# A change to a kernel

A Trainium2 kernel in Tile for eight cores. Each change is traced through the code before it is run; then its result is given, and at the end why.

## The inputs

From the reference program:

~~~python
D_MODEL = 1024
BATCH = 1
SEQ = 128
DEPTH = 2
DEC_BATCH = 1
DEC_SEQ = 1024
PAST_LEN = 128
GRID_W = 64
N_MIXERS = 2
N_HYENA = (DEPTH + 1) // 2
N_ATTN = DEPTH // 2
N_HEADS = 8
HEAD_DIM = D_MODEL // (2 * N_HEADS)
V_DIM = 2 * HEAD_DIM
ROPE_THETA = 10000.0
ROT_FREQS = HEAD_DIM // 4
Q_BLOCK = 128
HYENA_ORDER = 2
SHORT_W = 3
EMB_BANDS = 16
EMB_DIM = 1 + 2 * EMB_BANDS
FILTER_HIDDEN = 64
DECAY_TARGET = 1e-2
DECAY_PCT_SHORT = 0.3
DECAY_PCT_LONG = 1.5
D_FF = 2816
EPS = 1e-6
kernel_name = "hyena_diffattn_prefix_dit_step"
_drawn_inputs = setup_float32
def setup_float32(seed: int = 0) -> dict:
    key = jax.random.key(0)
    ks = iter(jax.random.split(key, 40))
    D = D_MODEL
    def nrm(shape, s):
        return jax.random.normal(next(ks), shape, jnp.float32) * s
    return {
        "x_prompt": nrm((BATCH, SEQ, D), 1.0),
        "x_sample": nrm((DEC_BATCH, DEC_SEQ, D), 1.0),
        "cache_k": nrm((DEC_BATCH, N_ATTN, N_HEADS, PAST_LEN, V_DIM), 1.0),
        "cache_v": nrm((DEC_BATCH, N_ATTN, N_HEADS, PAST_LEN, V_DIM), 1.0),
        "c": nrm((DEC_BATCH, D), 1.0),
        "c_ctx": nrm((D,), 1.0),
        "w_ada": nrm((DEPTH, D, 6 * D), 0.5 * D ** -0.5),
        "b_ada": nrm((DEPTH, 6 * D), 0.01),
        "norm_w": 1.0 + nrm((DEPTH, 4, D), 0.05),
        "hy_w_in": nrm((N_HYENA, D, 3 * D), D ** -0.5),
        "hy_b_in": nrm((N_HYENA, 3 * D), 0.01),
        "hy_w_short": nrm((N_HYENA, SHORT_W, 3 * D), SHORT_W ** -0.5),
        "hy_b_short": nrm((N_HYENA, 3 * D), 0.01),
        "hy_f_w1": nrm((N_HYENA, EMB_DIM, FILTER_HIDDEN), EMB_DIM ** -0.5),
        "hy_f_b1": nrm((N_HYENA, FILTER_HIDDEN), 0.1),
        "hy_f_freq": 1.0 + nrm((N_HYENA, FILTER_HIDDEN), 0.05),
        "hy_f_w2": nrm((N_HYENA, FILTER_HIDDEN, FILTER_HIDDEN), FILTER_HIDDEN ** -0.5),
        "hy_f_b2": nrm((N_HYENA, FILTER_HIDDEN), 0.1),
        "hy_f_w3": nrm((N_HYENA, FILTER_HIDDEN, 2 * D), FILTER_HIDDEN ** -0.5),
        "hy_d_bias": nrm((N_HYENA, D), 0.5),
        "hy_w_out": nrm((N_HYENA, D, D), D ** -0.5),
        "hy_b_out": nrm((N_HYENA, D), 0.01),
        "at_w_qkv": nrm((N_ATTN, D, 3 * D), D ** -0.5),
        "at_w_out": nrm((N_ATTN, D, D), D ** -0.5),
        "at_lambda_q1": nrm((N_ATTN, HEAD_DIM), 0.1),
        "at_lambda_k1": nrm((N_ATTN, HEAD_DIM), 0.1),
        "at_lambda_q2": nrm((N_ATTN, HEAD_DIM), 0.1),
        "at_lambda_k2": nrm((N_ATTN, HEAD_DIM), 0.1),
        "at_subln": 1.0 + nrm((N_ATTN, V_DIM), 0.05),
        "ffn_w_up": nrm((DEPTH, D, 2 * D_FF), D ** -0.5),
        "ffn_w_dw": nrm((DEPTH, 3, 2 * D_FF), 3 ** -0.5),
        "ffn_b_dw": nrm((DEPTH, 2 * D_FF), 0.01),
        "ffn_w_down": nrm((DEPTH, D_FF, D), D_FF ** -0.5),
    }
def setup_float32(seed=0):
    import zlib
    import numpy as np
    out = dict(_drawn_inputs(seed))
    spreads = {}
    factors = {'cache_k': 2.743,
     'hy_b_in': 8.0,
     'hy_b_short': 7.797,
     'hy_f_freq': 3.536,
     'hy_b_out': 62.226,
     'at_lambda_q1': 8.0,
     'at_lambda_k1': 8.0,
     'at_subln': 17.127,
     'ffn_b_dw': 8.0}
    for name, (base, spread) in spreads.items():
        noise = np.random.default_rng([zlib.crc32(name.encode()), seed]).standard_normal(out[name].shape)
        drawn = base * np.exp(spread * noise) if base else spread * noise
        out[name] = __import__('jax').numpy.asarray(drawn.astype(out[name].dtype))
    for name, factor in factors.items():
        out[name] = (out[name] * factor).astype(out[name].dtype)
    return out
def setup_inputs():
    return {k: jnp.asarray(v).astype(jnp.bfloat16) for k, v in setup_float32(0).items()}
~~~

## The kernel

This version passes the check below. Parts that the changes do not touch are left out, as marked.

~~~python
import math
import numpy as np
import ml_dtypes
import concourse.bass as bass
from concourse import mybir
from contextlib import ExitStack
BF = mybir.dt.bfloat16
F32 = mybir.dt.float32
ALU = mybir.AluOpType
AF = mybir.ActivationFunctionType
AX = mybir.AxisListType
G8 = [list(range(8))]
ALL = ("core_a", "core_b", "hbm")
EPS = 1e-6
NCH = 352
JW = (128, 128, 96)
def input_shard_spec():
    return {
        "x_prompt": (None, ALL, None),
        "x_sample": (None, ALL, None),
        "cache_k": (None, None, ALL, None, None),
        "cache_v": (None, None, ALL, None, None),
        "hy_d_bias": (None, ALL),
    }
def _bf(a):
    return np.ascontiguousarray(np.asarray(a, np.float64).astype(np.float32).astype(ml_dtypes.bfloat16))
def _consts():
    c = {}
    def zt(L):
        t = np.linspace(0.0, 1.0, L)[:, None]
        w = 2.0 * math.pi * np.arange(L)[:, None] / L
        bands = np.linspace(1e-4, 15, 16)
        return np.concatenate([t, np.cos(bands * w), -np.sin(bands * w)], axis=-1)
    eo = np.concatenate([np.arange(0, 1024, 2), np.arange(1, 1024, 2)])
    z = np.zeros((33, 1280))
    z[:, 0:1152] = np.concatenate([zt(1024)[eo], zt(128)], 0).T
    zh = _bf(z)
    c["zT"] = np.ascontiguousarray(np.concatenate([zh, _bf(z - zh.astype(np.float64))], 0))
    mn = math.log(1e-2) / 1.5
    mx = math.log(1e-2) / 0.3
    deltas = np.abs(np.linspace(mn, mx, 1024))
    dec = lambda L: np.exp(-np.linspace(0.0, 1.0, L)[:, None] * deltas)
    c["decay"] = _bf(np.concatenate([dec(1024)[eo], dec(128)], 0))
    n = np.arange(512)
    alt = 1.0 - 2.0 * (n % 2)
    pe = (np.outer(n, n) % 1024) * (2 * math.pi / 1024)
    po = (np.outer(2 * n + 1, n) % 2048) * (2 * math.pi / 2048)
    sE, sO = np.sin(pe), np.sin(po)
    sE[:, 0] = alt
    sO[:, 0] = alt
    for k_, m in (("cE", np.cos(pe)), ("cO", np.cos(po)), ("cOT", np.cos(po).T), ("sE", sE), ("sO", sO), ("sET", sE.T), ("sOT", sO.T)):
        c[k_] = _bf(m)
    p = np.arange(128)
# ... lines 54 to 66 left out
    c["sc"] = sc
    r = np.repeat(np.arange(16), 64).astype(np.float64)
    ci = np.tile(np.arange(64), 16).astype(np.float64)
    inv = 10000.0 ** (-np.arange(16) / 16.0)
# ... lines 71 to 73 left out
    c["rope"] = _bf(np.concatenate([np.tile(cos.T, (2, 1)), np.tile(sin.T, (2, 1))], 1))
    R = np.zeros((128, 128))
# ... lines 76 to 80 left out
    c["misc"] = _bf(np.concatenate([np.eye(128), np.full((128, 128), 1.0 / 1024), np.full((128, 128), 1.0 / 128), R.T, np.ones((128, 128))], 1))
    return c
def kernel(tc, ins, outs):
    nc = tc.nc
    V, S, P, T, SP = nc.vector, nc.scalar, nc.gpsimd, nc.tensor, nc.sync
    lam_init = 0.8 - 0.6 * math.exp(-0.3)
    K = {k: nc.inline_tensor(v, name="cst_" + k) for k, v in _consts().items()}
    pid = nc.partition_id()
    es = ExitStack()
    pp = es.enter_context(tc.sbuf_pool(name="pers", bufs=1))
    big = es.enter_context(tc.psum_pool(name="big", bufs=2))
    sm = es.enter_context(tc.psum_pool(name="sm", bufs=2))
    def bigt():
        return big.tile([128, 1536], F32, name="bigp", tag="bigp")
    def smt(shape=(128, 512), dt=F32):
        return sm.tile(list(shape), dt, name="smp", tag="smp")
    pin = lambda x: (tc.keep_in_program_order(x), x)[1]
    def dep(d, on):
        tc.add_manual_dep(d.ins, on.ins.name, mybir.DependencyInfo(mybir.DependencyClass.Sync, mybir.DependencyReason.DATA), reason="load window")
        return d
    def after(d, on):
        tc.add_manual_dep(d.ins, on.ins.name, mybir.DependencyInfo(mybir.DependencyClass.NoSync, mybir.DependencyReason.DATA), reason="issue order")
        return d
    ep_ = tc.sbuf_pool(name="early", bufs=1, side="right")
    ep = ep_.__enter__()
    hy = tc.sbuf_pool(name="hy", bufs=1)
    hyp = hy.__enter__()
    vc = pp.tile([16, 128], BF, name="vc")
    misc = pp.tile([128, 640], BF, name="misc")
    ident, on1024, on128, RT, ones = (misc[:, i * 128:(i + 1) * 128] for i in range(5))
    epst = pp.tile([128, 1], F32, name="epst")
    V.memset(epst[:], EPS)
    dmy = pp.tile([128, 1], F32, name="dmy")
    va = pp.tile([128, 128], BF, name="va")
    V.memset(va[:], 0.0)
    wadaA = ep.tile([128, 8, 256], BF, name="wadaA")
    xr = ep.tile([128, 1024], BF, name="xr")
    xpr = ep.tile([16, 1024], BF, name="xpr")
    wada = lambda l: ins["w_ada"][l].rearrange("(k p) n -> p k n", p=128)
    S.dma_start(vc[0:8, :], ins["c"].rearrange("o (k p) -> (o k) p", p=128))
    S.dma_start(vc[8:16, :], ins["c_ctx"].rearrange("(k p) -> k p", p=128))
    SP.dma_start(misc[:], K["misc"][:, :])
    SP.dma_start(wadaA[:], wada(0)[:, :, bass.ds(pid * 256, 256)])
    S.dma_start(va[81:83, :], ins["b_ada"][0].rearrange("(j p) -> j p", p=128)[bass.ds(pid * 2, 2), :])
    S.dma_start(va[0:64, :], ins["norm_w"].rearrange("l j (m p) -> (l j m) p", p=128))
    SP.dma_start(xr[:], ins["x_sample"][0])
    SP.dma_start(xpr[:], ins["x_prompt"][0])
    w_in = hyp.tile([128, 8, 384], BF, name="w_in")
    load_w_in = lambda s: SP.dma_start(w_in[:, :, s * 128:(s + 1) * 128], ins["hy_w_in"][0].rearrange("(k p) n -> p k n", p=128)[:, :, bass.ds(pid * 128 + s * 1024, 128)])
    fw1 = ep.tile([66, 64], BF, name="fw1")
    wf2 = ep.tile([128, 128], BF, name="wf2")
    V.memset(wf2[:], 0.0)
    zT = ep.tile([66, 1280], BF, name="zT")
# ... lines 134 to 138 left out
    vd = pp.tile([8, 128], BF, name="vd")
# ... lines 140 to 143 left out
    vl = pp.tile([4, 64], BF, name="vl")
    vb_ = pp.tile([128, 128], BF, name="vb_")
    V.memset(vb_[:], 0.0)
    vb2 = pp.tile([10, 128], BF, name="vb2")
    P.dma_start(vb_[65:68, :], ins["hy_b_in"][0].rearrange("(s q) -> s q", s=3)[:, bass.ds(pid * 128, 128)])
    P.dma_start(vb_[68:77, :], ins["hy_w_short"][0].rearrange("t (s q) -> (t s) q", s=3)[:, bass.ds(pid * 128, 128)])
    P.dma_start(vb_[77:80, :], ins["hy_b_short"][0].rearrange("(s q) -> s q", s=3)[:, bass.ds(pid * 128, 128)])
    SP.dma_start(vb_[64:65, :], ins["hy_d_bias"][:, :])
    SP.dma_start(vb_[80:81, :], ins["at_subln"][:, :])
    dec = ep.tile([128, 9, 128], BF, name="dec")
    D = {n: hyp.tile([128, 4, 512], BF, name="d" + n) for n in ("cE", "cO", "sE", "sO", "cOT", "sET", "sOT")}
    dX = hyp.tile([128, 384], BF, name="dX")
    wadaB = ep.tile([128, 8, 512], BF, name="wadaB")
    wadaC = pp.tile([128, 8, 1024], BF, name="wadaC", tag="wo")[:, :, 0:768]
    w3 = ep.tile([128, 2, 128], BF, name="w3")
    scv = pp.tile([128, 6], F32, name="scv")
    bout = pp.tile([128, 1024], BF, name="bout")
    V.memset(bout[:], 0.0)
    vb = pp.tile([16, 352], BF, name="vb")
    wo = [None, None]
    wo[0] = pp.tile([128, 8, 1024], BF, name="wo", tag="wo")
    def load4(t, src):
        return [SP.dma_start(t[:, 2 * q:2 * q + 2], src.rearrange("(k p) n -> p k n", p=128)[:, 2 * q:2 * q + 2]) for q in range(4)]
    def loads_small(on):
        for h in range(2):
            tc.keep_in_program_order(P.dma_start(w3[64 * h:64 * h + 64], ins["hy_f_w3"][0].rearrange("j (s q) -> j s q", s=2)[:, :, bass.ds(pid * 128, 128)]))
    def loads_small2():
        tc.keep_in_program_order(P.dma_start(scv[:], K["sc"][:, :]))
        for i, n in enumerate(["at_lambda_q1", "at_lambda_q2", "at_lambda_k1", "at_lambda_k2"]):
            tc.keep_in_program_order(P.dma_start(vl[i:1 + i, :], ins[n][:, :]))
        tc.keep_in_program_order(P.dma_start(vb2[0:4, :], ins["b_ada"][0].rearrange("(j p) -> j p", p=128)[bass.ds(pid * 4 + 16, 4), :]))
        tc.keep_in_program_order(P.dma_start(vb2[4:10, :], ins["b_ada"][1].rearrange("(j p) -> j p", p=128)[bass.ds(pid * 6, 6), :]))
# ... lines 176 to 194 left out
    def load_up(l):
        t = pp.tile([128, 8, 704], BF, name="wup", tag="wup")
        ds = []
        for s in range(2):
            for q in range(2):
                ds.append(SP.dma_start(t[:, 4 * q:4 * q + 4, s * NCH:(s + 1) * NCH], ins["ffn_w_up"][l].rearrange("(k p) n -> p k n", p=128)[:, 4 * q:4 * q + 4, bass.ds(pid * NCH + s * 2816, NCH)]))
        return t, ds
    x32 = pp.tile([128, 8, 144], F32, name="x32")
    pin(S.activation(dmy[:], epst[:], AF.Silu))
    ps = smt((128, 16), BF)
    T.transpose(ps[:], vc[:], ident[0:16, 0:16])
    sc_bf = pp.tile([128, 2, 8], BF, name="sc_bf")
    S.activation(sc_bf[:].rearrange("p a b -> p (a b)"), ps[:], AF.Silu)
    VT = pp.tile([128, 128], F32, name="VT")
    ps = smt((128, 128), BF)
    T.transpose(ps[:], va[:], ident)
    V.tensor_copy(VT[:, 0:64], ps[:, 0:64])
    V.tensor_copy(VT[:, 81:83], ps[:, 81:83])
    rstd = pp.tile([128, 144], F32, name="rstd")
    sq = pp.tile([128, 8, 144], BF, name="sq")
    def late_vectors():
        ps = smt((128, 128), BF)
        T.transpose(ps[:], vb_[:], ident)
        after(V.tensor_copy(VT[:, 64:81], ps[:, 64:81]), lastmod[0])
    def stats(src_sq, eps_out, pinned=False):
        ps = smt((128, 144))
        for m in range(8):
            T.matmul(ps[:], on1024, src_sq[:, m, :], start=(m == 0), stop=(m == 7))
        act = S.activation(eps_out[:], ps[:], AF.Sqrt, bias=epst[:])
        rc = V.reciprocal(eps_out[:], eps_out[:])
        if pinned:
            pin(rc)
        return act
    def warm(n, rhs=None):
        ps = smt()
        rhs = misc[:, 0:512] if rhs is None else rhs
        for _ in range(n):
            tc.keep_in_program_order(T.matmul(ps[:, 0:rhs.shape[-1]], ident, rhs, start=True, stop=True))
    def table(f):
        tc.keep_in_program_order(S.activation(dmy[:], epst[:], f))
    mymod = pp.tile([128, 24], F32, name="mymod")
    modA = pp.tile([128, 8, 4], F32, name="modA")
    modB = pp.tile([128, 8, 20], F32, name="modB")
    def ada(parts, dst, between=None):
        n0 = parts[0][3]
        for w, nc_, row, col in parts:
# ... lines 241 to 244 left out
            last = V.tensor_tensor(mymod[:, col:col + 2 * nc_].rearrange("p (j s) -> p j s", s=2), ps[:].rearrange("p (j s) -> p j s", s=2),
                            VT[:, row:row + nc_].unsqueeze(2).to_broadcast([128, nc_, 2]), op=ALU.add)
        n = dst.shape[-1]
        with tc.collective(replica_groups=G8, shared_outs=[dst[:]], sems=1) as cc:
            (r,) = cc.sems
            cc.remote_dma_broadcast_einops(dst[:], mymod[:, n0:n0 + n], remote_sem=r, repeat="R p f -> S p R f")
            if between:
                between(last)
            cc.wait_inc(r, 16, acquire=[dst[:]])
    ada([(wadaA, 2, 81, 0)], modA, loads_small)
    table(AF.Sqrt)
    rs0 = pp.tile([128, 4], F32, name="rs0")
    hb_ = pp.tile([128, 8, 144], BF, name="hb_")
    xn = pp.tile([128, 8, 144], BF, name="xn")
    ysq = pp.tile([128, 8, 144], BF, name="ysq")
    flat = lambda t: t[:].rearrange("p a b -> p (a b)")[:, 0:1024]
    xrn = flat(xn)
    xpn = flat(ysq)[0:16]
# ... lines 263 to 270 left out
    def load_x32():
        for i in range(2):
            px = smt((128, 4, 144), BF)
            for m in range(4):
                after(T.transpose(px[:, m, 0:128], xr[:, (4 * i + m) * 128:(4 * i + m + 1) * 128], ident), lasth)
            for m in range(4):
                T.transpose(px[:, m, 128:144], xpr[:, (4 * i + m) * 128:(4 * i + m + 1) * 128], ident[0:16, 0:16])
            S.activation(x32[:, 4 * i:4 * i + 4], px[:], AF.Copy)
    AB = pp.tile([128, 2, 2, 3, 8, 2], F32, name="AB")
    modt = pp.tile([128, 2, 48, 2], F32, name="modt")
    def prep(l, hb, which, pinned=False):
        pin_ = pin if pinned else (lambda x: x)
        md = modt[:, l, hb * 24:hb * 24 + 24, :]
        nw = lambda j: VT[:, (l * 4 + hb * 2 + j) * 8:(l * 4 + hb * 2 + j) * 8 + 8].unsqueeze(2).to_broadcast([128, 8, 2])
        if which == 0:
            pin_(V.scalar_tensor_tensor(AB[:, l, hb, 0], md[:, 8:16], 1.0, nw(0), op0=ALU.add, op1=ALU.mult))
            pin_(V.tensor_copy(AB[:, l, hb, 1], md[:, 0:8]))
        else:
            V.tensor_tensor(AB[:, l, hb, 2], md[:, 16:24], nw(1), op=ALU.mult)
    hx = [pp.tile([128, 8, 2, 144], BF, name=f"hx{i}") for i in range(4)]
    hxk = lambda k: hx[k // 2][:, :, k % 2]
    lastmod = [None]
    def modulate_and_gather(l, hb, between=None):
        A, B = AB[:, l, hb, 0], AB[:, l, hb, 1]
        with tc.collective(replica_groups=G8, shared_outs=[h[:] for h in hx], sems=4) as cc:
            rs = cc.sems
            for i in range(4):
                mm = slice(2 * i, 2 * i + 2)
                if (l, hb) == (0, 0):
                    x_ = big.tile([128, 2, 144], BF, name="bigp", tag="bigp")
                    for k, m in enumerate(range(2 * i, 2 * i + 2)):
                        pin(T.transpose(x_[:, k, 0:128], xrn[:, m * 128:(m + 1) * 128], ident))
                    def xp_tr():
                        for k, m in enumerate(range(2 * i, 2 * i + 2)):
                            pin(T.transpose(x_[:, k, 128:144], xpn[:, m * 128:(m + 1) * 128], ident[0:16, 0:16]))
                    if i:
                        xp_tr()
                    warm((2, 1, 0, 0)[i])
                    x_ = x_[:]
                else:
                    x_ = xn[:, mm]
                    xn_ = pin(V.tensor_tensor(x_, x32[:, mm], rstd[:].unsqueeze(1).to_broadcast([128, 2, 144]), op=ALU.mult))
                    if i:
                        after(xn_, lastmod[0])
                xb_ = hb_[:, mm, 128:144]
                def xs_part():
                    for k, m in enumerate(range(2 * i, 2 * i + 2)):
                        lastmod[0] = pin(V.tensor_scalar(hb_[:, m, 0:128], x_[:, k, 0:128], A[:, m, 0:1], B[:, m, 0:1], op0=ALU.mult, op1=ALU.add))
                def xp_part():
                    pin(V.tensor_tensor(xb_, x_[:, :, 128:144], A[:, mm, 1].unsqueeze(2).to_broadcast([128, 2, 16]), op=ALU.mult))
                    pin(V.tensor_tensor(xb_, xb_, B[:, mm, 1].unsqueeze(2).to_broadcast([128, 2, 16]), op=ALU.add))
                if (l, hb, i) == (0, 0, 0):
                    xs_part()
                    pin(V.reciprocal(rs0[0:16, 1:2], rs0[0:16, 3:4]))
                    pin(V.tensor_scalar(xpn, xpr[:], rs0[0:16, 1:2], None, op0=ALU.mult))
                    xp_tr()
                    xp_part()
                else:
                    xp_part()
                    xs_part()
                if i >= 2 and (l, hb) != (0, 0):
                    warm(5, hb_[:, mm].rearrange("p k n -> p (k n)"))
                cc.remote_dma_broadcast_einops(hx[i][:].rearrange("p r k n -> p r (k n)"), hb_[:, mm].rearrange("p k n -> p (k n)"),
                                               remote_sem=rs[i], repeat="R p f -> S p R f")
            if between:
                between()
            for i in range(4):
                cc.wait_inc(rs[i], 16, acquire=[hx[i][:]])
    def hmm(ps, lhs, ks, start, stop):
        M = lhs(0).shape[-1]
        first = None
        for k in ks:
            h = hxk(k)
            st, sp_ = start and k == ks[0], stop and k == ks[-1]
            w = lhs(k)
            for q in range(2):
                mm_ = T.matmul(ps[0:M, 512 + q * 512:1024 + q * 512].rearrange("p (r n) -> p r n", n=128), w, h[:, 4 * q:4 * q + 4, 0:128], start=st, stop=sp_)
                first = first or mm_
            lastmm[0] = T.matmul(ps[0:M, 382:510].rearrange("p (r n) -> p r n", n=16), w, h[:, :, 128:144], start=st, stop=sp_)
        return first
    yg = hb_
    rstd2 = pp.tile([128, 144], F32, name="rstd2")
    def yview(y2):
        return [t[:].rearrange("p (b n) -> p b n", b=3)[:, 0:2, 0:288].rearrange("p b (i n) -> p b i n", n=144) for t in y2]
    def yslot(y2, m):
        o = ((m % 4) // 2) * 512 + (m % 2) * 144
        return y2[m // 4][:, o:o + 144]
    def post(l, hb, y2):
        Gt = AB[:, l, hb, 2]
        yv = yview(y2)
        for i in range(2):
            S.activation(ysq[:, 4 * i:4 * i + 4].rearrange("p (b i) n -> p b i n", b=2), yv[i], AF.Square)
        stats(ysq, rstd2)
        if (l, hb) != (1, 1):
            warm(14)
        for i in range(2):
            for c, (a, b) in enumerate(((0, 128), (128, 144))):
                V.tensor_tensor(yg[:, 4 * i:4 * i + 4, a:b].rearrange("p (b i) n -> p b i n", b=2), yv[i][:, :, :, a:b],
                                Gt[:, 4 * i:4 * i + 4, c].rearrange("p (b i) -> p b i", b=2).unsqueeze(3).to_broadcast([128, 2, 2, b - a]), op=ALU.mult)
        for i in range(2):
            mm = slice(4 * i, 4 * i + 4)
            V.tensor_tensor(yg[:, mm], yg[:, mm], rstd2[:].unsqueeze(1).to_broadcast([128, 4, 144]), op=ALU.mult)
            if (l, hb) == (1, 1):
                V.tensor_tensor(hb_[:, mm], x32[:, mm], yg[:, mm], op=ALU.add)
                continue
            V.tensor_tensor(x32[:, mm], x32[:, mm], yg[:, mm], op=ALU.add)
            S.activation(sq[:, mm], x32[:, mm], AF.Square)
    VD = pp.tile([128, 8], F32, name="VD")
    fb = pp.tile([128, 3], F32, name="fb")
    wf1 = ep.tile([66, 2, 128], BF, name="wf1")
    TP = 2 * math.pi
    argt = ep.tile([128, 640], F32, name="argt")
    redt = ep.tile([128, 640], F32, name="redt")
    MAGIC = 12582912.0
    TPM = -6.2831850
    midproj = [None, None]
    lastmm = [None]
    def filt_layer(mms, bcol):
        for a, b in ((0, 512), (512, 640)):
            ps = smt()
            for i, (w, x) in enumerate(mms):
                midproj[bcol - 1] = mm_ = T.matmul(ps[:, 0:b - a], w, x[:, a:b], start=(i == 0), stop=(i == 1))
                if bcol == 2:
                    after(midproj[1], lastmm[0])
                else:
                    pin(mm_)
            after(S.activation(argt[:, a:b], ps[:, 0:b - a], AF.Identity, bias=fb[:, bcol:bcol + 1], scale=fb[:, 0:1]), sqrt0)
    def filt_dve():
        after(V.tensor_scalar(redt[:], argt[:], MAGIC, None, op0=ALU.add), lastmod[0])
        V.scalar_tensor_tensor(redt[:], redt[:], MAGIC, argt[:], op0=ALU.subtract, op1=ALU.subtract)
    with tc.high_priority():
        V.memset(wf1[:], 0.0)
        for h in range(2):
            pin(V.tensor_copy(wf1[:, h, 64 * h:64 * h + 64], fw1[:]))
        pin(V.tensor_copy(vd[0:3, 64:128], vd[0:3, 0:64]))
        psv = smt((128, 8), BF)
        pin(T.transpose(psv[:, 0:3], vd[0:3, :], ident[0:3, 0:3]))
        pin(V.tensor_copy(VD[:, 0:3], psv[:, 0:3]))
        pin(V.tensor_scalar(fb[:, 0:1], VD[:, 1:2], 1.0 / TP, None, op0=ALU.mult))
        pin(V.tensor_tensor(fb[:, 1:2], VD[:, 0:1], fb[:, 0:1], op=ALU.mult))
        pin(V.tensor_tensor(fb[:, 2:3], VD[:, 2:3], fb[:, 0:1], op=ALU.mult))
        filt_layer([(wf1[:, h], zT[:, 640 * h:640 * h + 640]) for h in range(2)], 1)
        pin(V.reciprocal(rs0[:, 0:1], rs0[:, 2:3]))
        pin(V.tensor_scalar(xrn, xr[:], rs0[:, 0:1], None, op0=ALU.mult))
        pin(V.tensor_copy(modt[:, 0, 0:16].rearrange("p (r j) s -> p r (j s)", r=8), modA[:]))
        prep(0, 0, 0, True)
        modulate_and_gather(0, 0, loads_small2)
    filt_dve()
    hid = ep.tile([128, 640], F32, name="hid")
    hhi = ep.tile([128, 640], BF, name="hhi")
    hlo = ep.tile([128, 640], BF, name="hlo")
# ... lines 422 to 425 left out
    def uproj(i, behind):
        for c in range(2):
            first = hmm(psu[c], lambda k: w_in[:, k, (2 - c) * 128:(3 - c) * 128], [2 * i, 2 * i + 1], i == 0, i == 3)
            if c == 0 and behind:
                after(first, behind)
            if i == 0 and c == 1:
                loads_dft(first)
# ... lines 433 to 437 left out
    hidf = ep.tile([128, 640], BF, name="hidf")
    hidb = ep.tile([128, 640], BF, name="hidb")
# ... lines 440 to 445 left out
    w3c = ep.tile([128, 2, 256], BF, name="w3c")
# ... lines 447 to 449 left out
    hpm = ep.tile([128, 9, 2, 128], BF, name="hpm")
    for t0, n in ((0, 2), (2, 2), (4, 1), (5, 2), (7, 2)):
        ps = smt()
        for i in range(n):
            t = t0 + i
            h = t // 5
            o, pr = (t - 5 * h) * 128, slice(64 * h, 64 * h + 64)
            T.matmul(ps[:, i * 256:(i + 1) * 256], hidf[pr, o:o + 128], w3c[pr, 0, :], start=True, stop=False)
            lasth = T.matmul(ps[:, i * 256:(i + 1) * 256], hidb[pr, o:o + 128], w3c[pr, 1, :], start=False, stop=True)
        V.tensor_tensor(hpm[:, t0:t0 + n], ps[:, 0:n * 256].rearrange("p (t a n) -> p t a n", t=n, a=2),
                        dec[:, t0:t0 + n].unsqueeze(2).to_broadcast([128, n, 2, 128]), op=ALU.mult)
    def sconv(c, s, behind=None):
        ps = psu[c]
        xb = hyp.tile([128, 1154], BF, name="xb", tag="xb", bufs=2)
# ... lines 464 to 466 left out
        u = hyp.tile([128, 1154], BF, name="u", tag=f"u{s}")
        t = hyp.tile([128, 1154], BF, name="ut", tag="ut", bufs=3)
        if c < 2:
            S.activation(t[:], xb[:], AF.Copy, scale=VT[:, 68 + s:69 + s])
        else:
            f_ = V.tensor_scalar(t[:], xb[:], VT[:, 68 + s:69 + s], None, op0=ALU.mult)
        if behind:
            after(f_, behind)
        V.tensor_scalar(u[:], xb[:], VT[:, 71 + s:72 + s], VT[:, 77 + s:78 + s], op0=ALU.mult, op1=ALU.add)
        V.tensor_tensor(u[:, 1:1154], u[:, 1:1154], t[:, 0:1153], op=ALU.add)
        t = hyp.tile([128, 1154], BF, name="ut", tag="ut", bufs=3)
        if c < 2:
            S.activation(t[:], xb[:], AF.Copy, scale=VT[:, 74 + s:75 + s])
        else:
            V.tensor_scalar(t[:], xb[:], VT[:, 74 + s:75 + s], None, op0=ALU.mult)
        V.tensor_tensor(u[:, 0:1153], u[:, 0:1153], t[:, 1:1154], op=ALU.add)
        return u
    U = [sconv(0, 2), sconv(1, 1)]
    ddg = hyp.tile([128, 128], BF, name="ddg")
    uu = hyp.tile([128, 1154], BF, name="uu")
    V.tensor_tensor(uu[:], U[0][:], U[1][:], op=ALU.mult)
    load_x32()
    psu[2] = bigt()
    after(hmm(psu[2], lambda k: w_in[:, k, 0:128], list(range(8)), True, True), lasth)
    Cp, Spf, Mp = dX[:, 0:128], dX[:, 128:256], dX[:, 256:384]
    kA = hyp.tile([128, 9, 128], BF, name="kA")
    kB = hyp.tile([128, 9, 128], BF, name="kB")
    kA2 = hyp.tile([128, 1, 128], BF, name="kA2")
    ur = hyp.tile([128, 9, 128], BF, name="ur", tag="u2")
    us = hyp.tile([128, 9, 128], BF, name="us", tag="u1")
    re = hyp.tile([128, 9, 128], BF, name="re")
    qq = hyp.tile([128, 9, 128], BF, name="qq")
    t2 = hyp.tile([128, 9, 128], BF, name="t2", tag="ut", bufs=3)
    t3 = hyp.tile([128, 9, 128], BF, name="t3", tag="ut", bufs=3)
    ckt = hyp.tile([1, 2, 2, 128], BF, name="ckt")
    nyq = hyp.tile([1, 128], BF, name="nyq")
    cuk = hyp.tile([1, 2, 2, 128], BF, name="cuk")
    RQ = hyp.tile([128, 2, 2, 4, 128], BF, name="RQ")
    def dftg(flt, which, h):
        ps = smt()
# ... lines 507 to 513 left out
        e = hyp.tile([128, 2, 2, 128], BF, name="eo", tag="eo", bufs=4)
        pv_ = ps[:].rearrange("p (o j n) -> p o j n", o=2, j=2)
        if not flt:
            S.activation(e[:], pv_, AF.Copy)
            dst = (ur, us)[which]
        else:
            dst = (kA, kB)[which]
            if h == 0:
                S.activation(e[:, :, 0], pv_[:, :, 0], AF.Copy, scale=scv[:, which:which + 1])
                S.activation(e[:, :, 1], pv_[:, :, 1], AF.Copy, scale=2.0 / 2048)
                if which == 1:
                    S.activation(ckt[:, 0, 1], pv_[0:1, 1, 0], AF.Copy, scale=2.0 / 2048)
                    pc = smt()
                    for t in range(4):
                        T.matmul(pc[0:1, 0:128], D["sE"][:, t, 0:1], hpm[:, t, 0, :], start=(t == 0), stop=(t == 3))
                    T.matmul(pc[0:1, 128:256], Spf[:, 0:1], hpm[:, 8, 0, :], start=True, stop=True)
                    S.activation(ckt[:, 0, 0], pc[0:1, 0:128], AF.Copy, scale=2.0 / 2048)
                    S.activation(nyq[:], pc[0:1, 128:256], AF.Copy, scale=1.0 / 256)
                    for o in range(2):
                        V.tensor_copy(ckt[:, 1, o], ckt[:, 0, 1 - o])
            else:
                S.activation(e[:], pv_, AF.Copy, scale=2.0 / 2048)
        V.tensor_tensor(dst[:, 4 * h:4 * h + 2], e[:, 0], e[:, 1], op=ALU.add)
        V.tensor_tensor(dst[:, 4 * h + 2:4 * h + 4], e[:, which], e[:, 1 - which], op=ALU.subtract)
        return e
    def products(a, b, which):
        if which == 0:
            V.tensor_tensor(re[:, a:b], ur[:, a:b], kA[:, a:b], op=ALU.mult)
            V.tensor_tensor(t3[:, a:b], ur[:, a:b], kB[:, a:b], op=ALU.mult)
            return
        V.tensor_tensor(t2[:, a:b], us[:, a:b], kB[:, a:b], op=ALU.mult)
        V.tensor_tensor(qq[:, a:b], us[:, a:b], kA2[:] if a == 8 else kA[:, a:b], op=ALU.mult)
        V.tensor_tensor(re[:, a:b], re[:, a:b], t2[:, a:b], op=ALU.subtract)
        V.tensor_tensor(qq[:, a:b], qq[:, a:b], t3[:, a:b], op=ALU.add)
    dftg(1, 0, 0)
    dftg(1, 0, 1)
    un = hyp.tile([128, 9, 128], BF, name="un", tag="un")
    ps = smt((128, 8, 128), BF)
# ... lines 552 to 555 left out
    ps = smt((128, 128), BF)
# ... lines 557 to 566 left out
    ps = smt()
# ... lines 568 to 589 left out
    ps = smt((128, 16), BF)
# ... lines 591 to 594 left out
    ps = smt((128, 8), BF)
    T.transpose(ps[0:64, 0:4], vl[:], ident[0:4, 0:4])
    V.tensor_copy(VD[0:64, 3:7], ps[0:64, 0:4])
    lamt = pp.tile([64, 2], F32, name="lamt")
    V.tensor_tensor(lamt[:], VD[0:64, 3:5], VD[0:64, 5:7], op=ALU.mult)
    on32 = pp.tile([64, 128], F32, name="on32")
    V.memset(on32[:], 1.0)
    ps = smt((128, 2))
    T.matmul(ps[:], on32[:], lamt[:], start=True, stop=True)
    lame = pp.tile([128, 3], F32, name="lame")
# ... lines 605 to 607 left out
    subw = pp.tile([128, 1], F32, name="subw")
# ... lines 609 to 617 left out
    def load_down(l, js):
        if wdn[l] is None:
            wdn[l] = dnp.tile([128, 8, 3, 1024], BF, name="wdn", tag="wdn")
        t = wdn[l]
        v = ins["ffn_w_down"][l].rearrange("(s c) n -> c s n", s=8)
        ds = []
        for j in js:
            for q in range(4):
                ds.append(SP.dma_start(t[0:JW[j], 2 * q:2 * q + 2, j, :], v[j * 128:j * 128 + JW[j], 2 * q:2 * q + 2, :]))
        return ds
    a2i = [pp.tile([128, 8, 144], BF, name=f"a2i{j}") for j in range(3)]
    a2o = [pp.tile([128, 8, 144], BF, name=f"a2o{j}") for j in range(3)]
    V.memset(a2i[2][96:128], 0.0)
    def a2a(cc, sem, j):
        cc.remote_dma_broadcast_einops(a2o[j][:], a2i[j][:], remote_sem=sem, rearrange="R p S f -> S p R f")
    with tc.collective(replica_groups=G8, shared_outs=[a2o[0][:]], sems=1) as cc:
        ps = bigt()
# ... lines 635 to 651 left out
        a2a(cc, cc.sems[0], 0)
        cc.wait_inc(cc.sems[0], 16, acquire=[a2o[0][:]])
    hy.__exit__(None, None, None)
    ffp = es.enter_context(tc.sbuf_pool(name="ff", bufs=1, reuse_waits="tile"))
    def out_proj(w, bias, on_start=None):
        warm(7)
        y2 = [bigt(), bigt()]
        for m in range(8):
            for k in range(8):
                mm_ = T.matmul(yslot(y2, m), w[:, k, m * 128:(m + 1) * 128], a2o[0][:, k, :], start=(k == 0), stop=(k == 7 and bias is None))
                if on_start and (m, k) == (0, 0):
                    on_start(mm_)
            if bias is not None:
                T.matmul(yslot(y2, m), bias[:, m * 128:(m + 1) * 128], ones[:, 0:72].unsqueeze(1).to_broadcast([128, 2, 72]), start=False, stop=True)
        return y2
# ... lines 667 to 670 left out
    modulate_and_gather(0, 1)
    atp = es.enter_context(tc.sbuf_pool(name="at", bufs=1, reuse_waits="tile"))
    wq = atp.tile([128, 8, 384], BF, name="wq")
    rope = atp.tile([128, 2, 1024], BF, name="rope")
    ckr = atp.tile([128, 128], BF, name="ckr")
    Vn = atp.tile([128, 10, 128], BF, name="Vn")
    def loads_attention(on):
        for d in load_down(0, (1, 2)):
            dep(d, on)
        wo[1] = pp.tile([128, 8, 1024], BF, name="wo", tag="wo")
# ... lines 681 to 690 left out
    def loads_ffn1(on):
        wup[1], ds = load_up(1)
        for d in ds + load_down(1, (0, 1, 2)):
            dep(d, on)
    def ffn(l, on_start=None):
        w = wup[l]
        with tc.collective(replica_groups=G8, shared_outs=[t[:] for t in a2o], sems=3) as cc:
            for j in range(3):
                M = JW[j]
                pg, pv = bigt(), bigt()
                lg = lambda k: w[:, k, j * 128:j * 128 + M]
                lv = lambda k: w[:, k, NCH + j * 128:NCH + j * 128 + M]
                if j == 0:
                    for i in range(4):
                        first = hmm(pg, lg, [2 * i, 2 * i + 1], i == 0, i == 3)
                        if on_start and i == 0:
                            on_start(first)
                        hmm(pv, lv, [2 * i, 2 * i + 1], i == 0, i == 3)
                else:
                    hmm(pg, lg, list(range(8)), True, True)
                    hmm(pv, lv, list(range(8)), True, True)
                cv = []
                for hf, ps in ((0, pg), (1, pv)):
                    c = lambda tap: VB[0:M, j, l * 8 + tap * 2 + hf:l * 8 + tap * 2 + hf + 1]
                    xb = ffp.tile([128, 1154], BF, name="xcv", tag=f"xcv{hf}")
                    P.memset(xb[0:M, 128:130], 0.0)
                    S.activation(xb[0:M, 130:1154], ps[0:M, 512:1536], AF.Copy)
                    S.activation(xb[0:M, 0:128], ps[0:M, 382:510], AF.Copy)
                    b = ffp.tile([128, 1154], BF, name="cvb", tag=f"cvb{hf}")
                    t = ffp.tile([128, 1154], BF, name="cvt", tag="cvt", bufs=3)
                    V.tensor_scalar(t[0:M], xb[0:M], c(0), None, op0=ALU.mult)
                    V.tensor_scalar(b[0:M], xb[0:M], c(1), c(3), op0=ALU.mult, op1=ALU.add)
                    V.tensor_tensor(b[0:M, 1:1154], b[0:M, 1:1154], t[0:M, 0:1153], op=ALU.add)
                    t = ffp.tile([128, 1154], BF, name="cvt", tag="cvt", bufs=3)
                    V.tensor_scalar(t[0:M], xb[0:M], c(2), None, op0=ALU.mult)
                    V.tensor_tensor(b[0:M, 0:1153], b[0:M, 0:1153], t[0:M, 1:1154], op=ALU.add)
                    cv.append(b)
                sg = ffp.tile([128, 1154], BF, name="sg", tag="cvt", bufs=3)
                S.activation(sg[0:M], cv[0][0:M], AF.Silu)
                V.tensor_tensor(a2i[j][0:M, :, 128:144], sg[0:M, 0:128].rearrange("p (r n) -> p r n", n=16), cv[1][0:M, 0:128].rearrange("p (r n) -> p r n", n=16), op=ALU.mult)
                V.tensor_tensor(a2i[j][0:M, :, 0:128], sg[0:M, 130:1154].rearrange("p (r n) -> p r n", n=128), cv[1][0:M, 130:1154].rearrange("p (r n) -> p r n", n=128), op=ALU.mult)
                a2a(cc, cc.sems[j], j)
                if j == 2:
                    table(AF.Sqrt)
            for j in range(3):
                cc.wait_inc(cc.sems[j], 16, acquire=[a2o[j][:]])
        y2 = [bigt(), bigt()]
        for j in range(3):
            for s, m in ([(s, m) for s in range(8) for m in range(8)] if j < 2 else [(s, m) for m in range(8) for s in range(8)]):
                    T.matmul(yslot(y2, m), wdn[l][0:JW[j], s, j, m * 128:(m + 1) * 128], a2o[j][0:JW[j], s, :], start=(j == 0 and s == 0 and m % 2 == 0), stop=(j == 2 and s == 7), skip_group_check=True)
        return y2
    VB = pp.tile([128, 3, 16], F32, name="VB")
    for j in range(3):
        ps = smt((128, 16), BF)
# ... lines 745 to 752 left out
    kT = atp.tile([128, 1280], BF, name="kT")
    qT = atp.tile([128, 1152], BF, name="qT")
    ps = smt((128, 128), BF)
    T.transpose(ps[:], ckr[:], ident)
    V.tensor_copy(kT[:, 0:128], ps[:])
    pk, pq = bigt(), bigt()
    for i in range(4):
        first = hmm(pk, lambda k: wq[:, k, 128:256], [2 * i, 2 * i + 1], i == 0, i == 3)
        if i == 0:
            loads_ffn1(first)
        hmm(pq, lambda k: wq[:, k, 0:128], [2 * i, 2 * i + 1], i == 0, i == 3)
    kvn = atp.tile([128, 256], BF, name="kvn")
    for g in range(2):
        ps = smt()
        for i in range(4):
            r = g * 4 + i
            for k in range(8):
                T.matmul(ps[:, i * 128:(i + 1) * 128], hxk(k)[:, r, 0:128], wq[:, k, 256:384], start=(k == 0), stop=(k == 7))
        S.activation(Vn[:, 1 + g * 4:5 + g * 4, :], ps[:].rearrange("p (a n) -> p a n", n=128), AF.Copy)
    for ps, dst, o, op_ in ((pk, kT, 128, 1152), (pq, qT, 0, 1024)):
        raw = atp.tile([128, 1024], BF, name="raw", tag="raw", bufs=2)
        sc_ = 1.0 if dst is kT else -0.125
        S.activation(raw[:], ps[:, 512:1536], AF.Copy, scale=sc_)
        S.activation(dst[:, op_:op_ + 128], ps[:, 382:510], AF.Copy, scale=sc_)
        t1 = atp.tile([128, 1024], BF, name="rt1", tag="rt1")
        V.tensor_tensor(t1[:], raw[:], rope[:, 0, :], op=ALU.mult)
        for q in range(2):
            p2 = smt()
            T.matmul(p2[:], RT, raw[:, q * 512:(q + 1) * 512], start=True, stop=True)
            t2_ = atp.tile([128, 512], BF, name="rt2", tag="rt2", bufs=2)
            V.tensor_tensor(t2_[:], p2[:], rope[:, 1, q * 512:(q + 1) * 512], op=ALU.mult)
            V.tensor_tensor(dst[:, o + q * 512:o + (q + 1) * 512], t1[:, q * 512:(q + 1) * 512], t2_[:], op=ALU.add)
    ps = smt()
    for k in range(8):
        T.matmul(ps[:, 0:128].rearrange("p (r n) -> p r n", n=16), wq[:, k, 256:384], hxk(k)[:, :, 128:144], start=(k == 0), stop=(k == 7))
    vxT = atp.tile([128, 128], BF, name="vxT")
    S.activation(vxT[:], ps[:, 0:128], AF.Copy)
    ps = smt((128, 128), BF)
    T.transpose(ps[:], vxT[:], ident)
    V.tensor_copy(kvn[:, 128:256], ps[:])
    V.tensor_copy(Vn[:, 9, :], kvn[:, 128:256])
    ps = smt((128, 128), BF)
    T.transpose(ps[:], kT[:, 1152:1280], ident)
    V.tensor_copy(kvn[:, 0:128], ps[:])
    kva = atp.tile([128, 8, 256], BF, name="kva", tag="rope")
    with tc.collective(replica_groups=G8, shared_outs=[kva[:]], sems=1) as cc:
        cc.remote_dma_broadcast_einops(kva[:], kvn[:], remote_sem=cc.sems[0], repeat="R p f -> S p R f")
        cc.wait_inc(cc.sems[0], 16, acquire=[kva[:]])
    SP.dma_start(outs[2][0, 0].rearrange("h p d -> p h d"), kva[:, :, 0:128])
    SP.dma_start(outs[3][0, 0].rearrange("h p d -> p h d"), kva[:, :, 128:256])
    sums = atp.tile([128, 9, 2], F32, name="sums")
    ssq = atp.tile([128, 9], F32, name="ssq")
    onat = atp.tile([128, 9, 128], BF, name="onat")
    pts, cds, PTs = {}, {}, {}
    def score(i, s):
        qcols, kcols, nk = blocks[i][0:3]
        ps = bigt()
# ... lines 810 to 812 left out
        st = atp.tile([128, 1], F32, name="st", tag="st", bufs=4)
        pin(V.tensor_reduce(st[:], ps[:, 0:nk], axis=AX.X, op=ALU.min))
        def finish():
            p = atp.tile([128, 1152], BF, name="pt", tag="pt", bufs=4)
            pts[i, s] = p
            pin(S.activation(p[:, 0:nk], ps[:, 0:nk], AF.Exp, bias=st[:], scale=-1.0, accum_out=sums[:, i, s:s + 1]))
        return finish
    def coef(i):
        c = atp.tile([128, 2], F32, name="cr", tag="cr", bufs=2)
        pin(V.reciprocal(c[:, 0:1], sums[:, i, 1:2]))
        pin(V.tensor_scalar(c[:, 1:2], c[:, 0:1], sums[:, i, 0:1], lame[:, 2:3], op0=ALU.mult, op1=ALU.mult))
        cds[i] = atp.tile([128, 128], BF, name="dg", tag="dg", bufs=2)
        pin(V.tensor_scalar(cds[i][:], ident, c[:, 1:2], None, op0=ALU.mult))
    def combine(i, g):
        nb = blocks[i][4]
        if g >= nb:
            return
        if g == 0:
            PTs[i] = atp.tile([128, 9, 128], BF, name="PT", tag="PT", bufs=2)
        n = min(4, nb - g)
        ps = smt()
        for h, w in ((0, ident), (1, cds[i][:])):
            for k in range(n):
                pin(T.matmul(ps[:, k * 128:(k + 1) * 128], pts[i, h][:, (g + k) * 128:(g + k + 1) * 128], w, start=(h == 0 and k == 0), stop=(h == 1), skip_group_check=True))
        src = ps[:, 0:n * 128].rearrange("p (a n) -> p a n", n=128)
        if g != 4:
            pin(S.activation(PTs[i][:, g:g + n], src, AF.Copy))
        else:
            pin(V.tensor_copy(PTs[i][:, g:g + n], src))
    def busy(ps, n):
        for _ in range(n):
            pin(T.matmul(ps[:, 128:512], ident, misc[:, 0:384], start=True, stop=True, skip_group_check=True))
    def pv(i):
        v0, nb = blocks[i][3:5]
        ps = smt()
        for kb in range(nb):
            pin(T.matmul(ps[:, 0:128], PTs[i][:, kb, :], Vn[:, v0 + kb, :], start=(kb == 0), stop=(kb == nb - 1)))
        busy(ps, 3)
        return lambda: pin(V.tensor_copy(onat[:, i], ps[:, 0:128]))
    def osum(i):
        osq = atp.tile([128, 128], BF, name="osq", tag="osq", bufs=2)
        pin(S.activation(osq[:], onat[:, i], AF.Square, accum_out=ssq[:, i:i + 1]))
    def subln(i0, i1, out):
        n = i1 - i0
        w = atp.tile([128, 3, 9], F32, name="slw", tag="slw", bufs=3)
        r1, v_, g_ = (w[:, j, 0:n] for j in range(3))
        V.reciprocal(r1, sums[:, i0:i1, 0])
        V.tensor_tensor(v_, r1, r1, op=ALU.mult)
        V.tensor_tensor(v_, v_, ssq[:, i0:i1], op=ALU.mult)
        pin(S.activation(v_, v_, AF.Sqrt, bias=epst[:], scale=1.0 / 128))
        V.reciprocal(g_, v_)
        V.tensor_tensor(g_, g_, r1, op=ALU.mult)
        for a in range(0, n, 4):
            m = min(4, n - a)
            ps = smt()
            for k in range(m):
                d = atp.tile([128, 128], BF, name="dg3", tag="dg3", bufs=4)
                V.tensor_scalar(d[:], ident, g_[:, a + k:a + k + 1], None, op0=ALU.mult)
                T.matmul(ps[:, k * 128:(k + 1) * 128], onat[:, i0 + a + k], d[:], start=(k == 0), stop=True, skip_group_check=True)
            S.activation(out(i0 + a, m), ps[:, 0:m * 128].rearrange("p (r n) -> p r n", n=16 if i0 + a == 0 else 128), AF.Copy, scale=subw[:])
    def osl(i, m):
        return a2i[0][:, :, 128:144] if i == 0 else a2i[0][:, i - 1:i - 1 + m, 0:128]
    with tc.collective(replica_groups=G8, shared_outs=[a2o[0][:]], sems=1) as cc:
        blocks = [(1024, 1152, 128, 9, 1)] + [(q * 128, 0, 1152, 0, 9) for q in range(8)]
        score(0, 0)()
        score(0, 1)()
        e1 = score(1, 0)
        for i in range(9):
            cp = None
            if i < 8:
                e1()
            if i >= 1:
                cp = pv(i - 1)
            coef(i)
            if cp:
                cp()
            if i < 8:
                e2 = score(i + 1, 1)
            else:
                table(AF.Sqrt)
            combine(i, 0)
            if i < 8:
                e2()
            combine(i, 4)
            if i < 7:
                e1 = score(i + 2, 0)
            combine(i, 8)
            if i >= 1:
                osum(i - 1)
        subln(0, 1, osl)
        subln(1, 7, osl)
        pv(8)()
        osum(8)
        subln(7, 9, osl)
        a2a(cc, cc.sems[0], 0)
        cc.wait_inc(cc.sems[0], 16, acquire=[a2o[0][:]])
    post(1, 0, out_proj(wo[1], None))
    stats(sq, rstd)
    table(AF.Silu)
    warm(10)
    modulate_and_gather(1, 1)
    post(1, 1, ffn(1))
    xo = atp.tile([128, 1024], BF, name="xo", tag="raw", bufs=2)
    xpo = atp.tile([16, 1024], BF, name="xpo", tag="rt1")
    ps = smt((128, 8, 128), BF)
    for m in range(8):
        T.transpose(ps[:, m, :], hb_[:, m, 0:128], ident)
    V.tensor_copy(xo[:].rearrange("p (m n) -> p m n", m=8), ps[:])
    ps = smt((16, 8, 128), BF)
    for m in range(8):
        T.transpose(ps[:, m, :], hb_[:, m, 128:144], ident)
    V.tensor_copy(xpo[:].rearrange("p (m n) -> p m n", m=8), ps[:])
    xpa = atp.tile([16, 4, 8, 256], BF, name="xpa", tag="PT2")
    xa = [h[:].rearrange("p r k n -> p r (k n)")[:, :, 0:256] for h in hx]
    with tc.collective(replica_groups=G8, shared_outs=[h[:] for h in hx] + [xpa[:]], sems=8) as cc:
        for i in range(4):
            cs = slice(256 * i, 256 * i + 256)
            cc.remote_dma_broadcast_einops(xa[i], xo[:, cs], remote_sem=cc.sems[2 * i], repeat="R p f -> S p R f")
            cc.remote_dma_broadcast_einops(xpa[:, i], xpo[:, cs], remote_sem=cc.sems[2 * i + 1], repeat="R p f -> S p R f")
        for i in range(4):
            cc.wait_inc(cc.sems[2 * i], 16, acquire=[hx[i][:]])
            cc.wait_inc(cc.sems[2 * i + 1], 16, acquire=[xpa[:, i]])
    for i in range(4):
        cs = slice(256 * i, 256 * i + 256)
        SP.dma_start(outs[1][0].rearrange("(r p) n -> p r n", p=128)[:, :, cs], xa[i])
        S.dma_start(outs[0][0].rearrange("(r p) n -> p r n", p=16)[:, :, cs], xpa[:, i])
    es.close()
~~~

## The check

Each version is built for the chip and then run in the instruction-level simulator with its race detector on. The run must end, and the outputs must be finite and agree with the reference within bounds. A version can fail by a data race, a semaphore race, a deadlock, NaN or inf, wrong values, a read of memory that it has not written, or a refusal by the build. The simulator fills memory that was never written with NaN and refuses most reads of bytes that still belong to an earlier tile. Tile gives a tile its slot at its first write; tiles of one tag take their slots in the order in which the code first writes them, while other ready work may be reordered; a deadlock over slots is found when the kernel is built. The race detector takes semaphore waits and drains, with what follows from them, as order. Queue order serves between TensorE's matmuls and transposes, except in the row-tile case below; on another engine it does not order a compute instruction's write after an earlier compute instruction's read, whatever the distance. It also counts as data races, when nothing orders them, two engines on one PSUM bank and 32-partition quadrant, reads included; two matmuls from different row tiles of one tiling mode into one bank and quadrant; and two Pool instructions in which different Q7 cores both read or both write the same 16 partitions, the cores being counted from each operand's start partition. A wait on an engine's compute instruction covers its earlier compute instructions. Most reads of SBUF or PSUM bytes last written under another tensor's name are refused, padding included.

## Change 1, to the kernel above

~~~diff
--- before.py
+++ after.py
@@ -3,6 +3,7 @@
 import ml_dtypes
 import concourse.bass as bass
 from concourse import mybir
+from concourse.libnrt import PhysicalAddress, get_dma_mask_from_physical, logical_to_physical_core_id
 from contextlib import ExitStack
 BF = mybir.dt.bfloat16
 F32 = mybir.dt.float32
@@ -367,12 +368,11 @@
             for c, (a, b) in enumerate(((0, 128), (128, 144))):
                 V.tensor_tensor(yg[:, 4 * i:4 * i + 4, a:b].rearrange("p (b i) n -> p b i n", b=2), yv[i][:, :, :, a:b],
                                 Gt[:, 4 * i:4 * i + 4, c].rearrange("p (b i) -> p b i", b=2).unsqueeze(3).to_broadcast([128, 2, 2, b - a]), op=ALU.mult)
+        if (l, hb) == (1, 1):
+            return
         for i in range(2):
             mm = slice(4 * i, 4 * i + 4)
             V.tensor_tensor(yg[:, mm], yg[:, mm], rstd2[:].unsqueeze(1).to_broadcast([128, 4, 144]), op=ALU.mult)
-            if (l, hb) == (1, 1):
-                V.tensor_tensor(hb_[:, mm], x32[:, mm], yg[:, mm], op=ALU.add)
-                continue
             V.tensor_tensor(x32[:, mm], x32[:, mm], yg[:, mm], op=ALU.add)
             S.activation(sq[:, mm], x32[:, mm], AF.Square)
     VD = pp.tile([128, 8], F32, name="VD")
@@ -914,26 +914,39 @@
     post(1, 1, ffn(1))
     xo = atp.tile([128, 1024], BF, name="xo", tag="raw", bufs=2)
     xpo = atp.tile([16, 1024], BF, name="xpo", tag="rt1")
-    ps = smt((128, 8, 128), BF)
-    for m in range(8):
-        T.transpose(ps[:, m, :], hb_[:, m, 0:128], ident)
-    V.tensor_copy(xo[:].rearrange("p (m n) -> p m n", m=8), ps[:])
-    ps = smt((16, 8, 128), BF)
-    for m in range(8):
-        T.transpose(ps[:, m, :], hb_[:, m, 128:144], ident)
-    V.tensor_copy(xpo[:].rearrange("p (m n) -> p m n", m=8), ps[:])
-    xpa = atp.tile([16, 4, 8, 256], BF, name="xpa", tag="PT2")
-    xa = [h[:].rearrange("p r k n -> p r (k n)")[:, :, 0:256] for h in hx]
-    with tc.collective(replica_groups=G8, shared_outs=[h[:] for h in hx] + [xpa[:]], sems=8) as cc:
-        for i in range(4):
-            cs = slice(256 * i, 256 * i + 256)
-            cc.remote_dma_broadcast_einops(xa[i], xo[:, cs], remote_sem=cc.sems[2 * i], repeat="R p f -> S p R f")
-            cc.remote_dma_broadcast_einops(xpa[:, i], xpo[:, cs], remote_sem=cc.sems[2 * i + 1], repeat="R p f -> S p R f")
-        for i in range(4):
-            cc.wait_inc(cc.sems[2 * i], 16, acquire=[hx[i][:]])
-            cc.wait_inc(cc.sems[2 * i + 1], 16, acquire=[xpa[:, i]])
-    for i in range(4):
-        cs = slice(256 * i, 256 * i + 256)
-        SP.dma_start(outs[1][0].rearrange("(r p) n -> p r n", p=128)[:, :, cs], xa[i])
-        S.dma_start(outs[0][0].rearrange("(r p) n -> p r n", p=16)[:, :, cs], xpa[:, i])
+    psx = big.tile([16, 8, 128], BF, name="bigp", tag="bigp")
+    for c in range(4):
+        mm = slice(2 * c, 2 * c + 2)
+        pin(V.tensor_tensor(yg[:, mm], yg[:, mm], rstd2[:].unsqueeze(1).to_broadcast([128, 2, 144]), op=ALU.mult))
+        pin(V.tensor_tensor(hb_[:, mm], x32[:, mm], yg[:, mm], op=ALU.add))
+        po = smt((128, 2, 128), BF)
+        for m in range(2):
+            pin(T.transpose(po[:, m, :], hb_[:, 2 * c + m, 0:128], ident))
+        for m in range(2):
+            pin(T.transpose(psx[:, 2 * c + m, :], hb_[:, 2 * c + m, 128:144], ident))
+        pin(S.activation(xo[:, 256 * c:256 * c + 256].rearrange("p (m n) -> p m n", m=2), po[:], AF.Copy))
+    pin(V.tensor_copy(xpo[:].rearrange("p (m n) -> p m n", m=8), psx[:]))
+    xpa = wo[1][0:16]
+    flx = [h[:].rearrange("p r k n -> p (r k n)") for h in hx]
+    NE = 8
+    with tc.collective(replica_groups=G8, shared_outs=[h[:] for h in hx] + [wo[1][:]], sems=5) as cc:
+        for arm in tc.SwitchCoreId([mybir.EngineType.Pool]):
+            rank = arm.logical % 8
+            me = logical_to_physical_core_id(arm.logical, arm.node_id_4)
+            to = logical_to_physical_core_id(arm.logical - rank, arm.node_id_4)
+            pa = PhysicalAddress.from_phys(to, node_id=arm.node_id_4)
+            legal = [e for e in range(16) if get_dma_mask_from_physical(me, to) >> e & 1]
+            mask = sum(1 << e for e in legal[:NE])
+            assert len(legal) >= NE
+            go = lambda o, i, s_: cc.remote_dma(o, i, remote_sem=cc.sems[s_], pid=pa.pnc, routing_id=pa.rid, dma_engine_mask=mask)
+            for c in range(4):
+                go(flx[c][:, rank * 256:rank * 256 + 256], xo[:, c * 256:c * 256 + 256], c)
+            go(xpa[:, rank], xpo[:], 4)
+            if rank == 0:
+                for c in range(4):
+                    cc.wait_inc(cc.sems[c], 8 * NE, acquire=[hx[c][:]])
+                cc.wait_inc(cc.sems[4], 8 * NE, acquire=[wo[1][:]])
+    for c in range(4):
+        SP.dma_start(outs[1][0].rearrange("(r p) n -> p r n", p=128)[:, :, 256 * c:256 * c + 256], flx[c][:, 0:2048].rearrange("p (r n) -> p r n", r=8))
+    S.dma_start(outs[0][0].rearrange("(r p) n -> p r n", p=16), xpa)
     es.close()
~~~

### Trace

1. The diff, hunk by hunk.
 - Import: adds `PhysicalAddress`, `get_dma_mask_from_physical` and `logical_to_physical_core_id`.
 - `post`: for (1,1) it returns after the products `yv*Gt`. The rstd2 multiply and residual add leave the function.
 - Tail compute: `psx` takes a `bigp` slot. Four passes over `c` take `po` from tag `smp`, write `xo` by ScalarE, and `xpo` by VectorE at the end.
 - Tail buffers: `xpa` becomes `wo[1][0:16]`; tag `PT2` goes; `flx` are flat views of the four `hx`.
 - Collective: 5 semaphores instead of 8, point-to-point `remote_dma` to rank 0, waits only in rank 0's arm.
 - Stores: four SP stores to `outs[1]`, one S store to `outs[0]`.

2. Is anything lost by the early return? For (1,1), the old loop ran the `yg` multiply and `hb_ = x32 + yg`, then `continue`, so `sq` and `x32` were never written there. The tail now runs `yg[:, mm]` times `rstd2`, then `hb_[:, mm] = x32[:, mm] + yg[:, mm]`, with `mm` = 0:2, 2:4, 4:6, 6:8. All 8 slices are covered. `rstd2` comes from `stats(ysq, rstd2)`, which is called before the return. The broadcast shape is [128,2,144], matching `mm`.

3. `yg = hb_`, so the second instruction has an output identical to its second input. Both use one address pattern, element for element; the fp32 `x32` operand rules out nothing here. All operands start at partition 0, so the quadrant condition for two SBUF inputs in the Trainium skill does not arise. The earlier readers of `hb_`, such as the sends of `modulate_and_gather(1, 1)`, precede the first-loop writes that the old version also made; the tile history covers those pairs, and the new instructions only follow them.

4. Can `psx` deadlock over `bigp`? Before it, `ffn(1)` leaves `y2 = [bigt(), bigt()]`, holding both slots. The readers of `y2[0]` are the Square and the two Gt products of `i=0` in `post`. None of those waits on `psx` or on any pinned tail instruction. `stats` in `post` uses `smp`, not `bigp`. At `c=0` the first `psx` transpose waits for those readers; they sit ahead on S and V. The pinned V instructions of `c=0` also need `rstd2` and all four products, so they naturally follow. The slot frees: no cycle.

5. `po` on `smp`, two slots: c=0 slot X, c=1 slot Y, c=2 waits for the ScalarE copy of c=0, c=3 for that of c=1. On PE, c=2's `po` transposes come after c=1's `psx` ones, and the copies need only earlier PE work. It closes without a ring.

6. Is there a bank clash? `psx` is [16, 8, 128] bf16: 8*128*2 = 2048 bytes, one bank. PE writes it in all four passes; VectorE reads only after the eighth transpose. `po` has 512 bytes in a bank of its own; ScalarE reads it after its two transposes. Two live tiles never share a bank. The transposes write 2-byte elements at unit step in runs of 128, starting at multiples of 256 bytes, so the pairs are aligned as the Trainium skill requires. They clear bits and overwrite, but do not disturb data in other columns.

7. `xo[:, 256c:256c+256]` as [128,2,128] is written from `po[:]`, same shape; c=0 writes columns 0–255 and c=3 768–1023. `xpo` is [16,1024] from 8*128. Both use old tags at old sizes, whole tiles written before sending. ScalarE reading PSUM and writing SBUF bf16 is legal.

8. Destination indices. `hx[c]` has 8*2*144 = 2304 elements per partition. Rank 0 writes 0–255, rank 3 768–1023, rank 7 1792–2047; the store reads `0:2048`. Eight disjoint pieces cover it on rank 0. `outs[1]` view [128,8,256] takes row r*128+p and columns 256c on, matching `xo` order (feature m*128+n, m=2c,2c+1).

9. `xpa = wo[1][0:16]` is [16,8,1024]; `xpa[:, rank]` takes [16,1024] from `xpo`. The `outs[0]` view is [16,8,1024]. `wo[1]` was last read by `out_proj(wo[1], None)`, before `modulate_and_gather(1, 1)`. It is the newest printed tile of tag `wo`; part of `loads_attention` is left out. `shared_outs` names `wo[1][:]` and all four `hx`, whose last readers are the `hmm` matmuls of `ffn(1)`, so the remote writes come under the collective's readiness for the very tiles that they overwrite. A later pool tile does not displace it, as `pp` lives until `es.close()`.

10. Do the counts fit? The old broadcast waited 16 for 8 senders, so 2 per sender, which fits 16 engines split over 8 destinations at one increment each. Now `mask` selects NE = 8 engines: 8 per sender, 8 senders, 64 = `8 * NE`. Semaphores 0–3 serve c, 4 serves `xpo`. One transfer per sender reaches each semaphore, and the wait asks for the full total, so partial completions of different senders cannot satisfy it early. Partition counts 128 and 16 both divide by 8. That one increment per masked engine is inferred from the old count; the Trainium skill does not describe this call.

11. Could an arm hang? Only rank 0 receives, and only it waits; ranks 1–7 have no increment to await. Rank 0 also sends to itself, completing the count of 8. `assert len(legal) >= NE` depends on a table not printed; nothing shown makes it fail.

12. Is rank 0's store ordered? The waits carry `acquire=[hx[c][:]]` and `acquire=[wo[1][:]]` inside the arm, and the SP and S stores that follow read those tiles. Tile's history then makes SP and S wait on Pool. On other ranks the stores read `hx` left from the last gather and weights in `wo[1]`, written under those same names: initialised, finite, no concurrent writer, as every remote write goes to rank 0.

13. Those other ranks store wrong rows to `outs[1]` and `outs[0]`. Does that count? Every core runs the same full-size stores; `outs` has no shard spec, so each core's copy is a replica, or the result is taken from one. The old version also had all eight cores store to these outputs with nothing ordering them, and it passes; so they are likely separate copies. Whether copies beyond rank 0's are compared is not printed. This remains the main risk, and it would show as wrong values.

14. Space: `PT2` (4*8*256*2 = 16384 bytes per partition) disappears and nothing is added in SBUF.

15. Weighing. The rewritten arithmetic, slots, banks and counts hold on the printed lines. The riskiest new access is the store from `flx` and `xpa`; on rank 0 it is closed by `cc.wait_inc(cc.sems[c], 8 * NE, acquire=[hx[c][:]])` and the matching wait on semaphore 4. The forecast is a pass, with a remainder for wrong values should all eight copies be compared, and a smaller one for the builder refusing the point-to-point call.

Verdict before the run: it passes the check (chance of passing: 64 in 100).

### Result

The version passed the check.

## Why change 1 passed

A near version read memory that it had not written, or went out of bounds:

~~~text
concourse.bass_interp.WorkerFailure: Worker process crashed during simulation: 3 (exit code 1), 4 (exit code 1), 7 (exit code 1), 8 (exit code 1)
Worker 3 raised RuntimeError: Attempt to read data for sbuf tensor xpa_3169 (id: 281) accessed memory that's potentially conflicting with
- qq_536 (line 499, id: 86)
- ckt_539 (line 502, id: 89)
- nyq_540 (line 503, id: 90)
- cuk_541 (line 504, 
~~~

From that version to this one (the hunks that bear on the fault; one other is left out):

~~~diff
--- before.py
+++ after.py
@@ -916,16 +915,20 @@
     xo = atp.tile([128, 1024], BF, name="xo", tag="raw", bufs=2)
     xpo = atp.tile([16, 1024], BF, name="xpo", tag="rt1")
-    ps = smt((128, 8, 128), BF)
-    for m in range(8):
-        T.transpose(ps[:, m, :], hb_[:, m, 0:128], ident)
-    V.tensor_copy(xo[:].rearrange("p (m n) -> p m n", m=8), ps[:])
-    ps = smt((16, 8, 128), BF)
-    for m in range(8):
-        T.transpose(ps[:, m, :], hb_[:, m, 128:144], ident)
-    V.tensor_copy(xpo[:].rearrange("p (m n) -> p m n", m=8), ps[:])
-    xpa = atp.tile([16, 8, 1024], BF, name="xpa", tag="PT2")
+    psx = big.tile([16, 8, 128], BF, name="bigp", tag="bigp")
+    for c in range(4):
+        mm = slice(2 * c, 2 * c + 2)
+        pin(V.tensor_tensor(yg[:, mm], yg[:, mm], rstd2[:].unsqueeze(1).to_broadcast([128, 2, 144]), op=ALU.mult))
+        pin(V.tensor_tensor(hb_[:, mm], x32[:, mm], yg[:, mm], op=ALU.add))
+        po = smt((128, 2, 128), BF)
+        for m in range(2):
+            pin(T.transpose(po[:, m, :], hb_[:, 2 * c + m, 0:128], ident))
+        for m in range(2):
+            pin(T.transpose(psx[:, 2 * c + m, :], hb_[:, 2 * c + m, 128:144], ident))
+        pin(S.activation(xo[:, 256 * c:256 * c + 256].rearrange("p (m n) -> p m n", m=2), po[:], AF.Copy))
+    pin(V.tensor_copy(xpo[:].rearrange("p (m n) -> p m n", m=8), psx[:]))
+    xpa = wo[1][0:16]
     flx = [h[:].rearrange("p r k n -> p (r k n)") for h in hx]
     NE = 8
-    with tc.collective(replica_groups=G8, shared_outs=[h[:] for h in hx] + [xpa[:]], sems=3) as cc:
+    with tc.collective(replica_groups=G8, shared_outs=[h[:] for h in hx] + [wo[1][:]], sems=5) as cc:
         for arm in tc.SwitchCoreId([mybir.EngineType.Pool]):
             rank = arm.logical % 8
@@ -937,15 +940,13 @@
             assert len(legal) >= NE
             go = lambda o, i, s_: cc.remote_dma(o, i, remote_sem=cc.sems[s_], pid=pa.pnc, routing_id=pa.rid, dma_engine_mask=mask)
-            for h in range(2):
-                cs = slice((rank % 4) * 512, (rank % 4) * 512 + 512)
-                go(flx[2 * h + rank // 4][:, cs], xo[:, h * 512:h * 512 + 512], h)
-            go(xpa[:, rank], xpo[:], 2)
+            for c in range(4):
+                go(flx[c][:, rank * 256:rank * 256 + 256], xo[:, c * 256:c * 256 + 256], c)
+            go(xpa[:, rank], xpo[:], 4)
             if rank == 0:
-                for h in range(2):
-                    cc.wait_inc(cc.sems[h], 8 * NE, acquire=[hx[2 * h][:], hx[2 * h + 1][:]])
-                cc.wait_inc(cc.sems[2], 8 * NE, acquire=[xpa[:]])
-    for h in range(2):
-        for q in range(2):
-            SP.dma_start(outs[1][0].rearrange("(r p) n -> p r n", p=128)[:, 4 * q:4 * q + 4, h * 512:h * 512 + 512], flx[2 * h + q][:, 0:2048].rearrange("p (r n) -> p r n", r=4))
-    S.dma_start(outs[0][0].rearrange("(r p) n -> p r n", p=16), xpa[:])
+                for c in range(4):
+                    cc.wait_inc(cc.sems[c], 8 * NE, acquire=[hx[c][:]])
+                cc.wait_inc(cc.sems[4], 8 * NE, acquire=[wo[1][:]])
+    for c in range(4):
+        SP.dma_start(outs[1][0].rearrange("(r p) n -> p r n", p=128)[:, :, 256 * c:256 * c + 256], flx[c][:, 0:2048].rearrange("p (r n) -> p r n", r=8))
+    S.dma_start(outs[0][0].rearrange("(r p) n -> p r n", p=16), xpa)
     es.close()
~~~

The riskiest access is `S.dma_start(outs[0][0].rearrange("(r p) n -> p r n", p=16), xpa)`. It runs on all eight cores, but every `go` targets rank 0, so on the other seven no transfer fills `xpa`. `xpa = wo[1][0:16]` keeps it legal: each core holds its own `wo[1]`, already read by `out_proj(wo[1], None)`, so its bytes are written under that name. The `flx` stores are covered alike, since every core's `hx` was filled by the gathers.

The near version had `xpa = atp.tile([16, 8, 1024], BF, name="xpa", tag="PT2")`. Its message refuses a read of `xpa_3169` over `qq_536`, `ckt_539`, `nyq_540` and `cuk_541`, tiles of the `hyp` pool that had closed. Only `xpa[:, rank]` arriving at rank 0 ever wrote that tile; likely the named workers are receivers of nothing. The checker's rule decides: most reads of bytes still belonging to an earlier tile are refused, and this store's read is one of them. In the kernel before the change, `repeat="R p f -> S p R f"` wrote `xpa` on every core.

On rank 0 the stores wait through `acquire=[hx[c][:]]` and `acquire=[wo[1][:]]` for 64, with 8 senders adding 8 each. After the join, the wait uses the largest count over the arms, and the join pads the others.

On a chip. No chip run of this version is shown, and a pass in the simulator leaves that open.

The trace in hindsight. The forecast was right. Step 12 decided it: on ranks 1 to 7 the stores read weights and gathered `hx`, "written under those same names".

Step 12 is false in "makes SP and S wait on Pool": `cc.wait_inc` executes nothing by default, and the stores themselves wait for the count. Step 11 is false in "only it waits": stores after the join wait for 64 on every rank, padded there.

Step 4 is false in "all four products": the pass `c=0` touches `yg[:, 0:2]`, which only the two products of `i=0` write. Its conclusion stands, since those two and the Square of `i=0` are the readers of `y2[0]`.

Step 10's one increment per engine was an inference; the pass supports its total of 64. Step 9 rested partly on left-out lines of `loads_attention`. The doubt in step 13 is settled for this check: the other ranks' stored rows did not fail it.

To carry over. When a broadcast becomes a gather to one core but the later stores still run on every core, check that each buffer they read was written under its own name on the cores that receive nothing.
